# A change to a kernel

A Trainium2 kernel in Tile. Each change is traced through the code before it is run; then its result is given, and at the end why.

## The inputs

From the reference program:

~~~python
D_MODEL = 1024
BATCH = 1
SEQ = 512
DEPTH = 1
DA_HEADS = 8
DA_DH = 64
DA_QK = DA_HEADS * 2 * DA_DH
DA_V = DA_HEADS * 2 * DA_DH
DA_QBLOCK = 128
ROPE_THETA = 10000.0
GDN_HEADS = 8
GDN_DK = 128
GDN_DV = 128
GDN_QK = GDN_HEADS * GDN_DK
GDN_VW = GDN_HEADS * GDN_DV
GDN_CONV_DIM = 2 * GDN_QK + GDN_VW
CONV_K = 5
GDN_CHUNK = 64
N_EXPERTS = 16
EXPERT_FF = 2048
CAP_FACTOR = 2
NORM_EPS = 1e-6
IN_WIDTH = 2 * DA_QK + DA_V + GDN_CONV_DIM + GDN_VW + 4 * GDN_HEADS + 2 * D_MODEL
CHUNK = 64
Q_BLOCK = 128
A_HEADS = 4
A_HEAD_DIM = 128
A_WIDTH = A_HEADS * A_HEAD_DIM
A_KV_RANK = 128
IDX_HEADS = 8
IDX_DIM = 64
TOPK_MAX = 256
B_HEADS = 4
B_KEY_DIM = 128
B_VAL_DIM = 128
B_WIDTH = B_HEADS * B_VAL_DIM
B_FORGET = B_HEADS * B_KEY_DIM
D_MIX = A_WIDTH + B_WIDTH
REL_BUCKETS = 32
REL_MAX_DIST = 256
DEEPNORM_ALPHA = (2.0 * DEPTH) ** 0.25
DEEPNORM_BETA = (8.0 * DEPTH) ** -0.25
LN_EPS = 1e-5
RMS_EPS = 1e-6
D_IN_PROJ = int(sum(n for _, n in _SPLITS))
def setup_inputs(seed=0):
    out = dict(first_inputs(seed))
    for name, value in second_inputs(seed + 1).items():
        if name != "x":
            out[name + "_2"] = value
    return out
def setup_inputs(seed=0):
    import zlib
    import numpy as np
    out = dict(_drawn_inputs(seed))
    spreads = {}
    factors = {'gdn_norm_w': 5.323,
     'lambda_q1': 5.717,
     'lambda_k1': 8.0,
     'subln_w': 4.576,
     'norm2_w': 4.173,
     'norm_f_w': 2.734,
     'w_uk_2': 3.175,
     'kv_norm_g_2': 8.0,
     'rel_bias_2': 8.0,
     'lb_logits_2': 4.594,
     'hgrn_norm_g_2': 5.81,
     'ln_b_2': 2.87}
    for name, (base, spread) in spreads.items():
        noise = np.random.default_rng([zlib.crc32(name.encode()), seed]).standard_normal(out[name].shape)
        drawn = base * np.exp(spread * noise) if base else spread * noise
        out[name] = __import__('jax').numpy.asarray(drawn.astype(out[name].dtype))
    for name, factor in factors.items():
        out[name] = (out[name] * factor).astype(out[name].dtype)
    return out
~~~

## The kernel

This version passes the check below. Parts that the changes do not touch are left out, as marked.

~~~python
import math
from contextlib import ExitStack
import numpy as np
import concourse.bass as bass
import concourse.tile as tile
from concourse import mybir
from concourse._compat import with_exitstack
F32 = mybir.dt.float32
F32R = mybir.dt.float32r
I32 = mybir.dt.int32
AF = mybir.ActivationFunctionType
ALU = mybir.AluOpType
AX = mybir.AxisListType
PSUM = bass.MemoryType.PSUM
S, D = 512, 1024
KD = D // 128
NT = S // 128
EPS = 1e-6
LAMBDA_INIT = 0.8 - 0.6 * math.exp(0.0)
_CONST_COLS = {}
def _constants():
    cols, at = [], 0
    def put(name, a):
        nonlocal at
        a = np.asarray(a, np.float32).reshape(128, -1)
        _CONST_COLS[name] = (at, a.shape[1])
        cols.append(a)
        at += a.shape[1]
# ... lines 29 to 44 left out
    for l, m in enumerate((16, 8, 4, 2, 1)):
        ok = (s_ // (2 * m) == t_ // (2 * m)) & (s_ % (2 * m) < m) & (t_ % (2 * m) >= m)
        lm[:, l] = np.tile(ok, (4, 1))
    put("lmask", lm)
    return np.ascontiguousarray(np.concatenate(cols, 1))
def _buckets():
    rel = np.arange(1024) - 511
    n = np.abs(rel)
    nf = np.maximum(n, 1).astype(np.float32)
    large = 8 + (np.log(nf / np.float32(8)) / np.float32(math.log(256 / 8)) * np.float32(8)).astype(np.int32)
    b = np.where(rel > 0, 16, 0) + np.where(n < 8, n, np.minimum(large, 15))
    return np.ascontiguousarray((b[None, :] == np.arange(32)[:, None]).astype(np.float32))
GATES = (1, 1, 1, 0, 4, 0, 0, 0, 1)
CONST = _constants()
BUCKETS = _buckets()
def build(ctx, tc, a, out, stop=None, dump=None):
    nc = tc.nc
    def bcast_rows(ap, n):
        return bass.AP(tensor=ap.tensor, offset=ap.offset, ap=[[0, 128]] + [[1, n]])
    cp = ctx.enter_context(tc.tile_pool(name="consts", bufs=1))
    cst = cp.tile([128, CONST.shape[1]], F32, name="cst")
    nc.sync.dma_start(cst[:, :128], a["const"][:, :128])
    def C(name):
        o, n = _CONST_COLS[name]
        return cst[:, o:o + n]
    ident, ones = C("ident"), C("ones")
    def power(o, i, e):
        ex = C("neghalf" if e < 0 else "half")
        if len(o.shape) == 3:
            ex = ex[:, :, None]
        nc.gpsimd.tensor_tensor(o, i, ex.to_broadcast(list(o.shape)), op=ALU.pow)
    pre = ctx.enter_context(ExitStack())
    pp = pre.enter_context(tc.tile_pool(name="psum", bufs=2, space=PSUM))
    def bank(tag, bufs=None):
        return pp.tile([128, 512], F32, name="ps_" + tag, tag=tag, bufs={"mm": 3, "ga": 2, "gs": 3}[tag])
    xp = pre.enter_context(tc.tile_pool(name="xp", reuse_waits="tile", bufs=1))
    wp = pre.enter_context(tc.tile_pool(name="wp", reuse_waits="tile", bufs=2))
    hT_hi = xp.tile([128, KD, S], F32R, name="hT_hi")
    hT_lo = xp.tile([128, KD, S], F32R, name="hT_lo")
    colv = cp.tile([128, 128], F32, name="colv")
    cvw = cp.tile([128, 120], F32, name="cvw")
    dtb = cp.tile([128, 2, 8], F32, name="dtb")
    nea = cp.tile([128, 2, 8], F32, name="nea")
    COL = {}
    x_t = a["x"][0].rearrange("(t p) d -> p t d", p=128)
    gp = pre.enter_context(tc.tile_pool(name="gp", reuse_waits="tile", bufs=1))
    ab_ctx = ExitStack()
    ap_ = ab_ctx.enter_context(tc.tile_pool(name="pab", reuse_waits="tile", bufs=1))
    with tc.tile_pool(name="ph", reuse_waits="tile", bufs=2) as hp:
        xts = []
        wraw = ap_.tile([128, KD, 32], F32, name="abraw", bufs=1)
        nc.scalar.dma_start(wraw, a["w_in"][0].rearrange("(k p) n -> p k n", p=128)[:, :, 7168:7200])
        abh = ap_.tile([128, KD, 32], F32R, name="abhi", bufs=1)
        nc.scalar.copy(abh, wraw)
        abl = ap_.tile([128, KD, 32], F32R, name="ablo", bufs=1)
        nc.vector.tensor_sub(abl, wraw, abh.bitcast(F32))
        for t in range(NT):
            xt = hp.tile([128, D], F32, name="xt", bufs=4)
# ... lines 103 to 105 left out
        rows = hp.tile([128, 128], F32, name="rows", bufs=1)
# ... lines 107 to 113 left out
        crow = hp.tile([128, 128], F32, name="crow", bufs=1)
# ... lines 115 to 118 left out
        ps = bank("gs")
        nc.tensor.transpose(ps[:, :128], rows, ident)
        nc.vector.tensor_copy(colv, ps[:, :128])
        st = hp.tile([128, 2, NT], F32, name="st", bufs=1)
        junk = hp.tile([128, D], F32, name="junk", bufs=1)
# ... lines 124 to 136 left out
        ps = bank("ga")
# ... lines 138 to 141 left out
    def dmp(name, ap):
        if dump and name in dump:
            nc.gpsimd.dma_start(dump[name], ap)
# ... lines 145 to 148 left out
    def wblock(src, c0, n=256, lo_on=None):
        raw = wp.tile([128, KD, 256], F32, name="wraw", bufs=2)
        nc.sync.dma_start(raw[:, :, :n], src[:, :, c0:c0 + n])
        hi = wp.tile([128, KD, 256], F32R, name="whi", bufs=2)
        nc.scalar.copy(hi[:, :, :n], raw[:, :, :n])
        lo = wp.tile([128, KD, 256], F32R, name="wlo", bufs=2)
        (lo_on or nc.vector).tensor_sub(lo[:, :, :n], raw[:, :, :n], hi[:, :, :n].bitcast(F32))
        return hi, lo
    def proj_cm(ps, w, m, xhi, xlo):
        hi, lo = w
        for k in range(KD):
            f, l = k == 0, k == KD - 1
            wh, wl = hi[:, k, m * 128:(m + 1) * 128], lo[:, k, m * 128:(m + 1) * 128]
            nc.tensor.matmul(ps, wh, xhi[:, k], start=f, stop=False)
            nc.tensor.matmul(ps, wh, xlo[:, k], start=False, stop=False)
            nc.tensor.matmul(ps, wl, xhi[:, k], start=False, stop=l)
    def proj_tm(ps, w, t, xhi, xlo):
        hi, lo = w
        tt = slice(t * 128, (t + 1) * 128)
        for k in range(KD):
            f, l = k == 0, k == KD - 1
            nc.tensor.matmul(ps, xhi[:, k, tt], hi[:, k], start=f, stop=False)
            nc.tensor.matmul(ps, xhi[:, k, tt], lo[:, k], start=False, stop=False)
            nc.tensor.matmul(ps, xlo[:, k, tt], hi[:, k], start=False, stop=l)
    C_QA, C_KA, C_VA, C_G, C_Z, C_AB, C_GA, C_GG = 0, 1024, 2048, 3072, 6144, 7168, 7200, 8224
    dp = ctx.enter_context(tc.tile_pool(name="dram", bufs=1, space=bass.MemoryType.DRAM))
    d_g = dp.tile([8, 2, S], F32, name="d_g")
    d_b = dp.tile([8, 2, S], F32, name="d_b")
    gcum = gp.tile([128, NT, 2, 8], F32, name="gcum")
    eg = gp.tile([128, NT, 2, 8], F32, name="eg")
    ngc = gp.tile([128, NT, 2, 8], F32, name="ngc")
    gl = gp.tile([128, NT, 2, 8], F32, name="gl")
    ekd = gp.tile([128, NT, 2, 8], F32, name="ekd")
    ps = bank("mm")
# ... lines 183 to 186 left out
    abr = ap_.tile([32, S], F32, name="abr")
    nc.scalar.copy(abr, ps[:32])
    ps = bank("ga")
    for t in range(NT):
        nc.tensor.transpose(ps[:, t * 32:(t + 1) * 32], abr[:, t * 128:(t + 1) * 128], ident[:32, :32])
    ps = ps[:, :128].rearrange("p (t c) -> p t c", t=NT)
    gbt = ap_.tile([128, NT, 32], F32, name="gbt")
    av = ap_.tile([128, NT, 16], F32, name="av")
    t0 = ap_.tile([128, NT, 16], F32, name="t0")
    t1 = ap_.tile([128, NT, 16], F32, name="t1")
    t2 = ap_.tile([128, NT, 16], F32, name="t2")
# ... lines 198 to 202 left out
    nc.scalar.activation(t0, t0, AF.Exp, scale=-1.0)
# ... lines 204 to 211 left out
    grow = ap_.tile([32, NT, 384], F32, name="grow")
    for t in range(NT):
        ps = bank("ga")
# ... lines 215 to 222 left out
    ps = bank("ga")
# ... lines 224 to 236 left out
    d_o = dp.tile([2, 8, 128, NT, 128], F32, name="d_o")
    gdn_ctx = pre.enter_context(ExitStack())
    gdn_close = gdn_ctx.close
    rg = gdn_ctx.enter_context(tc.tile_pool(name="gdn", reuse_waits="tile", bufs=1))
    XFs = []
    for i in range(1):
        t = rg.tile([128, 16, 128], F32, name=f"XF{i}")
        nc.gpsimd.memset(t, 0.0)
        XFs.append(t)
    def conv_silu(ps, tile_no, dst):
        acc = rg.tile([128, S], F32, name="cacc", tag="w512", bufs=3)
        th = rg.tile([128, S], F32, name="cth", tag="w512", bufs=3)
        def wj(j):
            return cvw[:, j * 24 + tile_no:j * 24 + tile_no + 1]
        nc.scalar.activation(acc, ps, AF.Copy, scale=wj(2))
# ... lines 252 to 256 left out
        nc.scalar.activation(th, acc, AF.Tanh, scale=0.5)
        nc.vector.scalar_tensor_tensor(dst, th, 1.0, acc, op0=ALU.add, op1=ALU.mult)
    def gdn(b):
        XF = XFs[0]
        h0 = 2 * b
        qk = [rg.tile([128, 2, S], F32, name="qk", bufs=4) for _ in range(2)]
        ktok = rg.tile([128, 2, NT, 128], F32, name="ktok", bufs=2)
        vtok = rg.tile([128, 2, NT, 128], F32, name="vtok", bufs=2)
        ssq = rg.tile([128, 2, 2, NT], F32, name="ssq", bufs=2)
        d_n = dp.tile([2, 2 * NT, 4, 32, 32], F32, name="d_n", bufs=2)
        d_s = dp.tile([2, S], F32, name="d_s", bufs=2)
        NM, QE = {}, {}
        def channel(w, which, j):
            ps = bank("mm")
            proj_cm(ps, w, j, hT_hi, hT_lo)
            dst = qk[j][:, which]
            conv_silu(ps, which * 8 + h0 + j, dst)
            sq = rg.tile([128, S], F32, name="sq", tag="w512", bufs=3)
            nc.scalar.activation(sq, dst, AF.Square)
            ps = bank("ga")
            for t in range(NT):
                nc.tensor.matmul(ps[:, t:t + 1], sq[:, t * 128:(t + 1) * 128], ones[:, 0:1], start=True, stop=True)
            nc.vector.tensor_scalar(ssq[:, which, j], ps[:, :NT], 4 * EPS, None, op0=ALU.add)
        wk = wblock(w_in, C_G + 1024 + h0 * 128, lo_on=nc.gpsimd)
        for j in range(2):
# ... lines 282 to 286 left out
            N2 = rg.tile([128, 2, NT, 128], F32, name="NM", bufs=3)
            for e in range(2):
                E = QE[e, j] = rg.tile([128, NT, 128], F32, name="E", bufs=8)
                N = NM[e, j] = N2[:, e]
# ... lines 291 to 301 left out
        ssr = rg.tile([8, 128], F32, name="ssr", bufs=2)
        nc.scalar.copy(ssr, pst[:8, :128])
        nc.sync.dma_start(d_s.rearrange("j (t c) -> (j t) c", t=NT), ssr)
        nb = rg.tile([64, 2, 32], F32, name="nb", bufs=2)
# ... lines 306 to 308 left out
        bq = rg.tile([64, 2, 32], F32, name="bq", bufs=2)
# ... lines 310 to 312 left out
        isc = rg.tile([128, 2, NT], F32, name="isc", bufs=2)
# ... lines 314 to 320 left out
        raw = rg.tile([64, 32, 32], F32, name="raw", tag="ppA")
# ... lines 322 to 325 left out
        L = rg.tile([64, 32, 32], F32, name="L", tag="ppB")
        tmp = rg.tile([64, 256], F32, name="tmp")
# ... lines 328 to 331 left out
        X = rg.tile([64, 32, 32], F32, name="X", tag="ppA")
# ... lines 333 to 341 left out
        XT = rg.tile([64, 32, 32], F32, name="XT", tag="ppB")
# ... lines 343 to 353 left out
        for j in range(2):
            ps = bank("mm")
            proj_cm(ps, wv, j, hT_hi, hT_lo)
            vT = rg.tile([128, S], F32, name="vT", tag="w512", bufs=3)
# ... lines 358 to 364 left out
        zs = rg.tile([128, NT, 256], F32, name="zs", bufs=2)
        for t in range(0, NT, 2):
# ... lines 367 to 369 left out
            th = rg.tile([128, 2, 256], F32, name="zth", tag="w512", bufs=3)
            nc.scalar.activation(th, ps, AF.Tanh, scale=0.5)
            nc.vector.scalar_tensor_tensor(zs[:, t:t + 2], th, 1.0, ps, op0=ALU.add, op1=ALU.mult)
        d_f = dp.tile([2, 8, 4, 32, 32], F32, name="d_f", bufs=2)
        d_c = dp.tile([2, 8, 4, 32, 32], F32, name="d_c", bufs=2)
# ... lines 375 to 378 left out
        C64 = rg.tile([128, 16, 64], F32, name="C64")
# ... lines 380 to 386 left out
        B = [slice(32 * k, 32 * k + 32) for k in range(4)]
        Co = [slice(0, 32), slice(32, 64), slice(0, 32), slice(32, 64)]
        ps = bank("gs").rearrange("p (u c) -> p u c", u=8)[:, :, :32]
# ... lines 390 to 394 left out
        TU = rg.tile([128, 8, 32], F32, name="TU")
# ... lines 396 to 411 left out
        H = [slice(0, 64), slice(64, 128)]
        ps = bank("gs").rearrange("p (u c) -> p u c", u=8)
# ... lines 414 to 416 left out
        TU2 = rg.tile([128, 8, 64], F32, name="TU2")
        nc.vector.tensor_copy(TU2, ps)
        ps = bank("gs").rearrange("p (u c) -> p u c", u=8)
# ... lines 420 to 424 left out
        oacc = rg.tile([128, 2, NT, 128], F32, name="oacc")
        St = [[None, None], [None, None]]
        seen = set()
        for s in range(NT):
            for j in range(2):
                for e in range(2):
# ... lines 431 to 437 left out
                    rr = rg.tile([128, 128], F32, name="rr", bufs=4)
# ... lines 439 to 456 left out
                    vn = rg.tile([128, 128], F32, name="vn", bufs=4)
# ... lines 458 to 463 left out
                    if s < NT - 1:
                        kd = rg.tile([128, 128], F32, name="kd", bufs=4)
                        nc.vector.tensor_scalar(kd, ktok[:, j, c], ekd[:, c, e, h:h + 1], None, op0=ALU.mult)
                        nc.tensor.matmul(psx[:, 0:128], kd, vn, start=True, stop=True)
                        Sn = rg.tile([128, 128], F32, name="St", bufs=8)
# ... lines 469 to 474 left out
        ms = rg.tile([128, 3, 2, NT], F32, name="ms", bufs=2)
        ogs = [rg.tile([128, NT, 128], F32, name="og", bufs=2) for _ in range(2)]
# ... lines 477 to 488 left out
    d_gt = dp.tile([2, 8, 128, S], F32, name="d_gt")
    def gates(i, m2_, pool):
        wg = wblock(w_in, (C_GG, C_GA)[i] + 256 * m2_, lo_on=nc.gpsimd)
        for m in range(2):
            pg = bank("mm")
            proj_cm(pg, wg, m, hT_hi, hT_lo)
            th = pool.tile([128, S], F32, name="gth", bufs=1)
            nc.scalar.activation(th, pg, AF.Tanh, scale=0.5)
            nc.sync.dma_start(d_gt[i, 2 * m2_ + m], th)
# ... lines 498 to 500 left out
        for _ in range(GATES[b]):
            gates(*todo.pop(0), rg)
        gdn(b)
    for _ in range(GATES[4]):
# ... lines 505 to 510 left out
    at = atp_ctx.enter_context(tc.tile_pool(name="attn", reuse_waits="tile", bufs=1))
    lam = gp.tile([128, 1], F32, name="lam")
    lv = at.tile([128, 4, 64], F32, name="lv")
    for i, nm in enumerate(("lambda_q1", "lambda_k1", "lambda_q2", "lambda_k2")):
        nc.gpsimd.dma_start(lv[:, i], bcast_rows(a[nm], 64))
    lj = at.tile([128, 2, 64], F32, name="lj")
    ls = at.tile([128, 4], F32, name="ls")
# ... lines 518 to 523 left out
    def rope(dst, ps, t):
        pv = ps.rearrange("p t (g c) -> p t g c", g=4)
        dv = dst.rearrange("p t (g c) -> p t g c", g=4)
        sw = at.tile([128, 2, 4, 64], F32, name="sw", bufs=2)
        for i in range(2):
            cb = cosb[:, t + i, None, :].to_broadcast([128, 4, 64])
            nc.vector.tensor_mul(dv[:, i], pv[:, i], cb)
            for hf in range(2):
                o, q = slice(32 * hf, 32 * hf + 32), slice(32 - 32 * hf, 64 - 32 * hf)
                sb = sinb[:, t + i, None, o].to_broadcast([128, 4, 32])
                nc.vector.tensor_mul(sw[:, i, :, o], pv[:, i, :, q], sb)
        nc.vector.tensor_add(dst, dst, sw.rearrange("p t g c -> p t (g c)"))
    def attention(b):
        wq_, wk_, wv_ = (wblock(w_in, c + 256 * b, lo_on=nc.gpsimd) for c in (C_QA, C_KA, C_VA))
        va = at.tile([128, NT, 256], F32, name="va", bufs=2)
        qr = at.tile([128, NT, 256], F32, name="qr", bufs=2)
        kr = at.tile([128, NT, 256], F32, name="kr", bufs=2)
# ... lines 541 to 549 left out
        for j in range(2):
            qs = at.tile([128, 2, S], F32R, name="qs", bufs=2)
            kh = at.tile([128, 2, S], F32R, name="kh", bufs=2)
            kl = at.tile([128, 2, S], F32R, name="kl", bufs=2)
            HF = (slice(0, 64), slice(64, 128))
# ... lines 555 to 570 left out
            l = at.tile([128, 2, 2, NT], F32, name="l", bufs=2)
            for t in range(NT):
                p = []
                for tt in range(2):
# ... lines 575 to 578 left out
                    mx = at.tile([128, 2], F32, name="mx", bufs=4)
                    nc.vector.reduce_max(mx[:, 0:1], ps, axis=AX.X)
                    nc.vector.tensor_scalar(mx[:, 1:2], mx[:, 0:1], -0.125, None, op0=ALU.mult)
                    e = at.tile([128, S], F32, name="e", bufs=4)
# ... lines 583 to 585 left out
                cf = at.tile([128, 1], F32, name="cf", bufs=4)
# ... lines 587 to 591 left out
                pt = at.tile([128, S], F32, name="pt", bufs=2)
# ... lines 593 to 596 left out
            sq = at.tile([128, NT, 128], F32, name="asq")
            pv = pso.rearrange("p (t c) -> p t c", t=NT)
            nc.scalar.activation(sq, pv, AF.Square)
            m2 = at.tile([128, 2, NT], F32, name="m2", bufs=2)
# ... lines 601 to 605 left out
            oa = at.tile([128, NT, 128], F32, name="oa", bufs=2)
# ... lines 607 to 610 left out
        for _ in range(GATES[5 + b]):
# ... lines 612 to 616 left out
    d_t0 = dp.tile([4, 1024], F32, name="d_t0")
    d_t = dp.tile([4, 128, 1024], F32, name="d_t")
    with tc.tile_pool(name="ptb", reuse_waits="tile", bufs=1) as tb:
        tabT = tb.tile([4, 1024], F32, name="tabT")
        rb = tb.tile([32, 4], F32, name="rb")
        nc.gpsimd.dma_start(rb, a["rel_bias_2"])
        oh = tb.tile([32, 1024], F32, name="oh")
# ... lines 624 to 631 left out
    pj = pre.enter_context(tc.tile_pool(name="pj", reuse_waits="tile", bufs=1))
    def split_T(src, h, w, c):
        hi = pj.tile([128, 8, S], F32R, name="sT_hi") if h == 0 else split_T.t[0]
        lo = pj.tile([128, 8, S], F32R, name="sT_lo") if h == 0 else split_T.t[1]
        split_T.t = (hi, lo)
        ld = pj.tile([128, NT, 128], F32, name="ld", bufs=4)
        nc.sync.dma_start(ld, d_o[src, h])
        ps = bank("ga")
        for t in range(NT):
            nc.tensor.transpose(ps[:, t * 128:(t + 1) * 128], ld[:, t], ident)
        nc.scalar.activation(hi[:, h], ps, AF.Copy, scale=w)
        nc.vector.scalar_tensor_tensor(lo[:, h], ps, w, hi[:, h].bitcast(F32), op0=ALU.mult, op1=ALU.subtract)
    wcol = pj.tile([128, 2], F32, name="wcol")
    nc.vector.tensor_scalar(wcol[:, 0:1], colv[:, COL["gdn_norm_w"]:COL["gdn_norm_w"] + 1], 0.5, None, op0=ALU.mult)
    nc.vector.tensor_scalar(wcol[:, 1:2], colv[:, COL["subln_w"]:COL["subln_w"] + 1], 1.0 - LAMBDA_INIT, None,
                            op0=ALU.mult)
    mg = pj.tile([128, 8, S], F32, name="mg")
    for i, (src, wn) in enumerate(((0, "w_proj_gdn"), (1, "w_proj_attn"))):
# ... lines 650 to 653 left out
        for m2_ in range(4):
            wy = wblock(wsrc, 256 * m2_)
            for m in range(2):
                c = 2 * m2_ + m
                th = pj.tile([128, S], F32, name="gth", bufs=3)
                nc.sync.dma_start(th, d_gt[i, c])
# ... lines 660 to 670 left out
    wsrc = a["w_out"][0].rearrange("(k p) n -> p k n", p=128)
    main_ctx = ctx.enter_context(ExitStack())
    mp = main_ctx.enter_context(tc.tile_pool(name="main", reuse_waits="tile", bufs=1, side="right"))
    x1 = mp.tile([128, NT, D], F32, name="x1")
    nc.sync.dma_start(x1, x_t)
    for m2_ in range(4):
        w = wblock(wsrc, 256 * m2_)
        for t in range(0, NT, 2):
            ps = bank("mm").rearrange("p (t c) -> p t c", t=2)
            proj_tm(ps[:, 0], w, t, mhi, mlo)
            proj_tm(ps[:, 1], w, t + 1, mhi, mlo)
            xv = x1[:, t:t + 2, 256 * m2_:256 * m2_ + 256]
            nc.vector.scalar_tensor_tensor(xv, ps, 0.5, xv, op0=ALU.mult, op1=ALU.add)
    dmp("x1", x1)
    pre.close()
    if stop == "x1":
        return
    NE, CAP, FF = 16, 64, 2048
    moe = ctx.enter_context(ExitStack())
    pm = moe.enter_context(tc.tile_pool(name="pm", bufs=1, space=PSUM))
    ew = moe.enter_context(tc.tile_pool(name="ew", bufs=1, side="right", reuse_waits="tile"))
    mw = moe.enter_context(tc.tile_pool(name="mw", bufs=1, reuse_waits="tile"))
    NW = 10
    def mbank(tag, bufs):
        return pm.tile([128, 512], F32, name="pm_" + tag, tag=tag, bufs=bufs)
    G = mw.tile([128, NT, NE * CAP], F32R, name="G")
    aff = mw.tile([128, NT, NE], F32, name="aff")
    st = mw.tile([128, 4, NT], F32, name="mst")
    with tc.tile_pool(name="rt", bufs=1, reuse_waits="tile") as rt:
        wr = rt.tile([128, KD, NE], F32, name="wr")
        nc.gpsimd.dma_start(wr, a["w_router"][0].rearrange("(k p) e -> p k e", p=128))
        n2 = rt.tile([128, D], F32, name="n2")
        nc.gpsimd.dma_start(n2, bcast_rows(a["norm2_w"], D))
        xT = mw.tile([128, KD, S], F32, name="xT", tag="h2h")
        for k in range(KD):
            ps = mbank("gu", 4)
            for t in range(NT):
                nc.tensor.transpose(ps[:, t * 128:(t + 1) * 128], x1[:, t, k * 128:(k + 1) * 128], ident)
            w = colv[:, COL["norm2_w"] + k:COL["norm2_w"] + k + 1]
            nc.scalar.activation(xT[:, k], ps, AF.Copy, scale=w)
        psl = mbank("sc", 1)
        for t in range(NT):
            for k in range(KD):
                nc.tensor.matmul(psl[:, t * NE:(t + 1) * NE], xT[:, k, t * 128:(t + 1) * 128], wr[:, k],
                                 start=k == 0, stop=k == KD - 1)
        junk = mw.tile([128, NT, D], F32, name="mjunk", tag="h2l")
        for t in range(NT):
            nc.scalar.activation(junk[:, t], x1[:, t], AF.Square, accum_out=st[:, 0, t:t + 1])
        nc.vector.tensor_scalar(st[:, 1], st[:, 0], 1.0 / D, EPS, op0=ALU.mult, op1=ALU.add)
        power(st[:, 2], st[:, 1], -0.5)
        rstd_b = st[:, 2, :].unsqueeze(2).to_broadcast([128, NT, NE])
        lg = rt.tile([128, NT, NE], F32, name="lg")
        nc.vector.tensor_tensor(lg, psl[:, :NT * NE].rearrange("p (t e) -> p t e", t=NT), rstd_b, op=ALU.mult)
        sm = rt.tile([128, 3, NT], F32, name="sm")
        nc.vector.tensor_reduce(sm[:, 0], lg, axis=AX.X, op=ALU.max)
        nc.vector.tensor_tensor(lg, lg, sm[:, 0, :].unsqueeze(2).to_broadcast([128, NT, NE]), op=ALU.subtract)
        nc.scalar.activation(lg, lg, AF.Exp)
        nc.vector.tensor_reduce(sm[:, 1], lg, axis=AX.X, op=ALU.add)
        nc.vector.reciprocal(sm[:, 2], sm[:, 1])
        nc.vector.tensor_tensor(aff, lg, sm[:, 2, :].unsqueeze(2).to_broadcast([128, NT, NE]), op=ALU.mult)
        ps = mbank("sc", 1)
        for t in range(NT):
            nc.tensor.transpose(ps[:NE, t * 128:(t + 1) * 128], aff[:, t], ident)
        wk = rt.tile([NE, S], F32, name="tk")
        nc.vector.tensor_copy(wk, ps[:NE])
        for r in range(CAP // 8):
            m8 = rt.tile([NE, 8], F32, name="m8", bufs=2)
            nc.vector.max(m8, wk)
            nc.vector.match_replace(wk, m8, wk, -1.0)
        msk = rt.tile([NE, S], F32, name="msk")
        slot = rt.tile([NE, S], F32, name="slot")
        nc.vector.tensor_scalar(msk, wk, 0.0, None, op0=ALU.is_lt)
        nc.vector.tensor_tensor_scan(slot, msk, msk, 0.0, op0=ALU.add, op1=ALU.bypass)
        nc.vector.tensor_mul(slot, slot, msk)
        ps = mbank("sc", 1)
        for t in range(NT):
            nc.tensor.transpose(ps[:, t * NE:(t + 1) * NE], slot[:, t * 128:(t + 1) * 128], ident[:NE, :NE])
        sl = rt.tile([128, NT, NE], F32, name="sl")
        nc.vector.tensor_copy(sl, ps[:, :NT * NE].rearrange("p (t e) -> p t e", t=NT))
        for q in range(4):
            for t in range(NT):
                nc.vector.tensor_tensor(G[:, t, q * 256:(q + 1) * 256].rearrange("p (e s) -> p e s", e=4),
                                        C("iota1")[:, None, :].to_broadcast([128, 4, CAP]),
                                        sl[:, t, 4 * q:4 * q + 4].unsqueeze(2).to_broadcast([128, 4, CAP]),
                                        op=ALU.is_equal)
        h2h = mw.tile([128, NT, D], F32R, name="h2h")
        h2l = mw.tile([128, NT, D], F32R, name="h2l")
        for t in range(NT):
            h2 = rt.tile([128, D], F32, name="h2", bufs=1)
            nc.vector.scalar_tensor_tensor(h2, x1[:, t], st[:, 2, t:t + 1], n2, op0=ALU.mult, op1=ALU.mult)
            nc.scalar.copy(h2h[:, t], h2)
            nc.vector.tensor_sub(h2l[:, t], h2, h2h[:, t].bitcast(F32))
# ... lines 763 to 766 left out
    def eload(src):
        t = ew.tile([128] + list(src.shape[1:]), F32, name="ew", tag="ew", bufs=NW)
        nc.sync.dma_start(t, src)
        return t
    xsT = None
    HALF = (slice(0, 64), slice(64, 128))
    n_pairs = 1 if stop == "moe1" else NE // 2
    for p in range(n_pairs):
        if p % 2 == 0:
            xsT = mw.tile([128, KD, 256], F32, name="xsT", bufs=2)
            qc = slice(p * 128, p * 128 + 256)
            for k in range(0, KD, 2):
                ps = mbank("sc", 1)
                for kk in range(2):
                    for t in range(NT):
                        for i, hh in enumerate((h2h, h2l)):
                            nc.tensor.matmul(ps[:, kk * 256:kk * 256 + 256],
                                             hh[:, t, (k + kk) * 128:(k + kk + 1) * 128], G[:, t, qc],
                                             start=t == 0 and i == 0, stop=t == NT - 1 and i == 1)
                nc.vector.tensor_copy(xsT[:, k:k + 2], ps.rearrange("p (k c) -> p k c", k=2))
        xo = (p % 2) * 128
        pc = slice(p * 128, (p + 1) * 128)
        ps = mbank("sc", 1)
        for t in range(NT):
            nc.tensor.transpose(ps[:, t * 128:(t + 1) * 128], G[:, t, pc].bitcast(F32), ident)
        GT = mw.tile([128, S], F32R, name="GT", bufs=2)
        nc.vector.tensor_copy(GT, ps)
        ps = mbank("sc", 1)
        for t in range(NT):
            nc.tensor.matmul(ps[:, :NE], G[:, t, pc].bitcast(F32), aff[:, t], start=t == 0, stop=t == NT - 1)
        tv = mw.tile([128, 1], F32, name="tv", bufs=2)
        for i in range(2):
            nc.vector.tensor_copy(tv[HALF[i]], ps[HALF[i], 2 * p + i:2 * p + i + 1])
        psy = [mbank("y", 2) for _ in range(2)]
        for f in range(FF // 512):
            fs = slice(f * 512, (f + 1) * 512)
            pgu = []
            for nm in ("w_gate", "w_up"):
                ps = mbank("gu", 4)
                for k0 in (0, 4):
                    ws = [eload(wv[nm][2 * p + i, :, k0:k0 + 4, fs]) for i in range(2)]
                    for k in range(4):
                        for i in range(2):
                            nc.tensor.matmul(ps[HALF[i]], xsT[:, k0 + k, xo + 64 * i:xo + 64 * i + 64], ws[i][:, k],
                                             start=k0 + k == 0, stop=k0 + k == KD - 1)
                pgu.append(ps)
            sg = mw.tile([128, 512], F32, name="sg", bufs=2)
            nc.scalar.activation(sg, pgu[0], AF.Silu)
            nc.vector.tensor_mul(sg, sg, pgu[1])
            ps = mbank("tr", 1)
            for c in range(4):
                nc.tensor.transpose(ps[:, c * 128:(c + 1) * 128], sg[:, c * 128:(c + 1) * 128], ident)
            aT = mw.tile([128, 4, 128], F32, name="aT", bufs=2)
            nc.scalar.copy(aT, ps.rearrange("p (c s) -> p c s", c=4))
# ... lines 821 to 828 left out
        yh = mw.tile([128, D], F32R, name="yh", bufs=1)
        yl = mw.tile([128, D], F32R, name="yl", bufs=1)
# ... lines 831 to 846 left out
    ALPHA = 2.0 ** 0.25
    po = ctx.enter_context(ExitStack())
    pq = po.enter_context(tc.tile_pool(name="pq", bufs=1, space=PSUM))
    qx = po.enter_context(tc.tile_pool(name="qx", bufs=1, reuse_waits="tile"))
    def pbank(tag):
        return pq.tile([128, 512], F32, name="pq_" + tag, tag=tag, bufs=1 if tag in ("tr", "o") else 2)
    d_r = dp.tile([NT, 128, D], F32, name="d_r")
    XT4 = [[qx.tile([128, 4, S], F32R, name=f"x2{n}{i}", tag=f"x{n}{i}") for i in range(2)] for n in "hl"]
    def x2(n, k):
        return XT4[n][k // 4][:, k % 4]
    with tc.tile_pool(name="qn", bufs=1, reuse_waits="tile") as qn:
        st = qn.tile([128, 3, NT], F32, name="fst")
        fw = qn.tile([128, D], F32, name="fw")
        nc.scalar.dma_start(fw, bcast_rows(a["norm_f_w"], D))
        nc.scalar.mul(fw, fw, ALPHA)
        for t in range(NT):
            junk = qn.tile([128, D], F32, name="fjunk", bufs=1)
# ... lines 864 to 878 left out
    q2 = po.enter_context(tc.tile_pool(name="q2", bufs=1, reuse_waits="tile"))
    w_in2 = a["w_in_2"][0].rearrange("(k p) n -> p k n", p=128)
    def wsplit(raw, n=2048, lo_on=None):
        hi = qx.tile([128, 2048], F32R, name="w2hi", bufs=2)
        nc.scalar.copy(hi[:, :n], raw[:, :n])
        lo = qx.tile([128, 2048], F32R, name="w2lo", bufs=2)
        (lo_on or nc.gpsimd).tensor_sub(lo[:, :n], raw[:, :n], hi[:, :n].bitcast(F32))
        return hi, lo
    def wblock2(c0, lo_on=None):
        raw = qx.tile([128, 2048], F32, name="w2raw", bufs=2)
        rv = raw.rearrange("p (k n) -> p k n", k=KD)
        if isinstance(c0, tuple):
            for i, c in enumerate(c0):
                nc.sync.dma_start(rv[:, :, 128 * i:128 * i + 128], w_in2[:, :, c:c + 128])
        else:
            nc.sync.dma_start(rv, w_in2[:, :, c0:c0 + 256])
        return [v.rearrange("p (k n) -> p k n", k=KD) for v in wsplit(raw, lo_on=lo_on)]
    def cm2(ps, w, m):
        for k in range(KD):
            f, l = k == 0, k == KD - 1
            wh, wl = (v[:, k, m * 128:(m + 1) * 128] for v in w)
            nc.tensor.matmul(ps, wh, x2(0, k), start=f, stop=False)
            nc.tensor.matmul(ps, wh, x2(1, k), start=False, stop=False)
            nc.tensor.matmul(ps, wl, x2(0, k), start=False, stop=l)
    def tm2(ps, w, t):
        tt = slice(t * 128, (t + 1) * 128)
        for k in range(KD):
            f, l = k == 0, k == KD - 1
            nc.tensor.matmul(ps, x2(0, k)[:, tt], w[0][:, k], start=f, stop=False)
            nc.tensor.matmul(ps, x2(0, k)[:, tt], w[1][:, k], start=False, stop=False)
            nc.tensor.matmul(ps, x2(1, k)[:, tt], w[0][:, k], start=False, stop=l)
    B_Q, B_CKV, B_IQ, B_IK, B_AG, B_BQ, B_BF, B_BI, B_BG = 0, 512, 640, 1152, 1224, 1736, 2248, 2760, 3272
    def cm_block(c0, nb, fn, lo_on=None):
        for i in range(nb // 2):
            w = wblock2(c0 + 256 * i, lo_on)
            for m in range(2):
                ps = pbank("mm")
                cm2(ps, w, m)
                fn(2 * i + m, ps)
    iqs = [q2.tile([128, 4, S], F32R, name="iqs", tag="p8", bufs=3) for _ in range(2)]
    def put_iq(i, ps):
        for hf in range(2):
            p, o = HALF[hf], HALF[1 - hf]
            q, c = iqs[i // 2], 2 * (i % 2) + hf
            nc.scalar.copy(q[p, c], ps[p])
            nc.vector.tensor_sub(q[o, c], ps[p], q[p, c].bitcast(F32))
    ctok = q2.tile([128, NT, 128], F32, name="ctok")
    ikt = q2.tile([128, NT, 128], F32, name="ikt", tag="u", bufs=2)
    iw = q2.tile([128, NT, 8], F32, name="iw")
    w = wblock2((B_CKV, B_IK), nc.vector)
    gkv = q2.tile([128, 128], F32, name="gkv")
    nc.scalar.dma_start(gkv, bcast_rows(a["kv_norm_g_2"], 128))
    cs = q2.tile([128, 3, NT], F32, name="cs")
    for t in range(0, NT, 2):
        ps = pbank("mm").rearrange("p (t c) -> p t c", t=2)
# ... lines 934 to 940 left out
    for t in range(NT):
        junk = q2.tile([128, 128], F32, name="cjunk", bufs=1)
# ... lines 943 to 947 left out
    cT = q2.tile([128, S], F32, name="cT")
    ikh = q2.tile([128, S], F32R, name="ikh")
    ikl = q2.tile([128, S], F32R, name="ikl")
    for src, hi, lo in ((ikt, ikh, ikl), (ctok, cT, None)):
        ps = pbank("a")
# ... lines 953 to 957 left out
    SELB = q2.tile([128, 1280], F32, name="selb")
    SEL = [SELB[:, 64 * t * (t + 1):64 * (t + 1) * (t + 2)] for t in range(NT)]
    nc.gpsimd.memset(SEL[0], 0.0)
    nc.gpsimd.memset(SEL[0][0:64, 64:128], -1e30)
    def score(t):
        nk = (t + 1) * 128
        sc = SEL[t]
        for h in range(8):
# ... lines 966 to 969 left out
            r = q2.tile([128, S], F32, name="relu", tag="y", bufs=3)
# ... lines 971 to 977 left out
    def select(t):
        nk = (t + 1) * 128
        sc = SEL[t]
        for _ in range(16):
            m8 = q2.tile([128, 8], F32, name="pm8", bufs=2)
            nc.vector.max(m8, sc)
            nc.vector.match_replace(sc, m8, sc, -3e38)
        nc.vector.tensor_scalar(sc, sc, -2e38, -1e30, op0=ALU.is_gt, op1=ALU.mult)
    wuv = q2.tile([128, 4, 128], F32, name="wuv")
    nc.scalar.dma_start(wuv, a["w_uv_2"][0].rearrange("h r v -> r h v"))
    qlt = q2.tile([128, 4, S], F32, name="qlt")
    def put_q(h, ps):
        aq = q2.tile([128, S], F32, name="aq", tag="y", bufs=3)
        nc.scalar.copy(aq, ps)
        ps = pbank("mm")
        nc.tensor.matmul(ps, wuk[:, h], aq, start=True, stop=True)
        nc.scalar.activation(qlt[:, h], ps, AF.Copy, scale=128.0 ** -0.5)
    ga = q2.tile([128, 4, S], F32, name="ga")
    def put_silu2(dst):
        def fn(i, ps):
            o = dst(i)
            th = q2.tile([128, S], F32, name="sth", tag="u", bufs=2)
            nc.scalar.activation(th, ps, AF.Tanh, scale=0.5)
            nc.vector.scalar_tensor_tensor(o, th, 1.0, ps, op0=ALU.add, op1=ALU.mult)
        return fn
    def dsa(t):
        nk, nt = (t + 1) * 128, t + 1
        tt = slice(t * 128, (t + 1) * 128)
        if t < 2:
            bm = qx.tile([128, 4, S], F32, name="bm", tag=("xh0", "xl0")[t])
        else:
            bm = q2.tile([128, 4, S], F32, name="bm", tag="p8", bufs=3)
# ... lines 1010 to 1012 left out
        for h in range(4):
            ps = pbank("a")
            nc.tensor.matmul(ps[:, :nk], qlt[:, h, tt], cT[:, :nk], start=True, stop=True)
            L = q2.tile([128, S], F32, name="L2", tag="y", bufs=3)
            mx = q2.tile([128, 4], F32, name="mx2", bufs=4)
# ... lines 1018 to 1027 left out
        ps = pbank("o")
        for c in range(nt):
            nc.tensor.matmul(ps, ctok[:, c], bm[:, :, c * 128:(c + 1) * 128], start=c == 0, stop=c == nt - 1)
        ol = q2.tile([128, 4, 128], F32, name="ol", tag="y", bufs=3)
        nc.scalar.copy(ol, ps.rearrange("p (h q) -> p h q", h=4))
        ps = pbank("tr").rearrange("p (h q) -> p h q", h=4)
        for h in range(4):
            nc.tensor.matmul(ps[:, h], wuv[:, h], ol[:, h], start=True, stop=True)
        oa2 = q2.tile([128, 4, 128], F32, name="oa2", tag="y", bufs=3)
        nc.vector.tensor_tensor(oa2, ps, ga[:, :, tt], op=ALU.mult)
        dh = q2.tile([128, 4, 128], F32R, name="dh", bufs=2)
        dl = q2.tile([128, 4, 128], F32R, name="dl", bufs=2)
        nc.scalar.activation(dh, oa2, AF.Copy, scale=0.5)
        nc.vector.scalar_tensor_tensor(dl, oa2, 0.5, dh.bitcast(F32), op0=ALU.mult, op1=ALU.subtract)
        return dh, dl
    lbr = q2.tile([8, 128], F32, name="lbr")
    nc.scalar.dma_start(lbr, a["lb_logits_2"].rearrange("l (h c) -> (l h) c", c=128))
    ghr = q2.tile([4, 128], F32, name="ghr")
    nc.scalar.dma_start(ghr, a["hgrn_norm_g_2"].rearrange("o (h c) -> (o h) c", c=128))
    ps = pbank("tr")
    nc.tensor.transpose(ps[:, :8], lbr, ident[:8, :8])
    nc.tensor.transpose(ps[:, 8:12], ghr, ident[:4, :4])
    lbc = q2.tile([128, 5, 4], F32, name="lbc")
    nc.vector.tensor_copy(lbc[:, 0:2], ps[:, :8].rearrange("p (l h) -> p l h", l=2))
    ghc = q2.tile([128, 4], F32, name="ghc")
# ... lines 1053 to 1061 left out
    def hd(dct, i, nm):
        dct[i] = q2.tile([128, S], F32, name=nm, bufs=2)
        return dct[i]
    def put_f(i, ps):
        sg = q2.tile([128, S], F32, name="sth", tag="u", bufs=2)
        f = q2.tile([128, S], F32, name="sth", tag="u", bufs=2)
        nc.scalar.activation(sg, ps, AF.Sigmoid)
        nc.vector.tensor_scalar(f, sg, lbc[:, 1, i:i + 1], lbc[:, 0, i:i + 1], op0=ALU.mult, op1=ALU.add)
        nc.vector.tensor_scalar(hd(kb, i, "kb"), f, -1.0, 1.0, op0=ALU.mult, op1=ALU.add)
        nc.scalar.activation(f, f, AF.Ln)
        b = hd(bb, i, "bb")
        for c in range(NT):
            cc = slice(c * 128, (c + 1) * 128)
            nc.vector.tensor_tensor_scan(b[:, cc], ones, f[:, cc], 0.0, op0=ALU.mult, op1=ALU.add)
    def hgrn_in(i):
        eng = nc.vector if i else nc.gpsimd
        cm_block(B_BF + 256 * i, 2, lambda m, ps: put_f(2 * i + m, ps))
        cm_block(B_BQ + 256 * i, 2, put_silu2(lambda m: hd(qb, 2 * i + m, "qb")))
        w = wblock2(B_BI + 256 * i, eng)
        vb[i] = q2.tile([128, NT, 256], F32, name="vb", bufs=1)
        for t in range(0, NT, 2):
            ps = pbank("mm").rearrange("p (t c) -> p t c", t=2)
            tm2(ps[:, 0], w, t)
            tm2(ps[:, 1], w, t + 1)
            nc.scalar.copy(vb[i][:, t:t + 2], ps)
        cm_block(B_BG + 256 * i, 2, put_silu2(lambda m: hd(gbt_, 2 * i + m, "gb2")), eng)
    lm = C("lmask").rearrange("p (l c) -> p l c", l=5)
    scbs = [q2.tile([128, NT, 128], F32, name=f"scb{i}") for i in range(2)]
# ... lines 1090 to 1092 left out
    def hgrn_a(h):
# ... lines 1094 to 1096 left out
        if not hc:
            hc.extend(q2.tile([128, 4, S], F32R, name="hc", tag="p8", bufs=3) for _ in range(2))
        sq = pbank("a").rearrange("p (c t) -> p c t", c=NT)
        for m in (64, 32, 16, 8, 4, 2, 1):
            nb = S // (2 * m)
            W = q2.tile([128, nb, 2, m], F32, name="W", tag="w", bufs=5)
# ... lines 1103 to 1128 left out
        tm = q2.tile([128, NT, 5, 32], F32, name="tm", bufs=1)
# ... lines 1130 to 1133 left out
        ts = q2.tile([128, NT, 32], F32, name="ts", bufs=1)
# ... lines 1135 to 1138 left out
    def hgrn_b(h):
# ... lines 1140 to 1143 left out
        dq = q2.tile([128, S], F32, name="W", tag="x", bufs=3)
# ... lines 1145 to 1148 left out
        dg = q2.tile([128, NT], F32, name="dg", bufs=2)
        nc.vector.tensor_copy(dg, psd[:, :NT])
        qi = q2.tile([128, S], F32, name="W", tag="x", bufs=3)
        nc.scalar.activation(qi, bv, AF.Exp)
        el = q2.tile([128, NT], F32, name="el", bufs=2)
        nc.vector.tensor_copy(el, qi.rearrange("p (c s) -> p c s", c=NT)[:, :, 127])
        nc.gpsimd.tensor_mul(qi, qi, qv)
        ko = q2.tile([128, NT, 128], F32, name="W", tag="x", bufs=3)
# ... lines 1157 to 1159 left out
        ps = pbank("tr")
        for c in range(NT - 1):
            nc.tensor.transpose(ps[:, c * 128:(c + 1) * 128], ko[:, c], ident)
        kt = q2.tile([128, NT - 1, 128], F32, name="kt", bufs=1)
# ... lines 1164 to 1166 left out
        for c in range(NT):
# ... lines 1168 to 1171 left out
            if c < NT - 1:
                ps = pbank("b")
                nc.tensor.matmul(ps[:, :128], kt[:, c], v, start=True, stop=True)
                Sn = q2.tile([128, 128], F32, name="hS", bufs=2)
# ... lines 1176 to 1180 left out
        ob = q2.tile([128, NT, 128], F32, name="ob", tag="x", bufs=3)
# ... lines 1182 to 1184 left out
        hs = q2.tile([128, 3, NT], F32, name="hs", bufs=2)
        for c in range(NT):
            junk = q2.tile([128, 128], F32, name="cjunk", bufs=1)
# ... lines 1188 to 1191 left out
        ps = pbank("tr")
        for c in range(NT):
            nc.tensor.transpose(ps[:, c * 128:(c + 1) * 128], ob[:, c], ident)
        og2 = q2.tile([128, S], F32, name="W", tag="x", bufs=3)
# ... lines 1196 to 1206 left out
    wuk = q2.tile([128, 4, 128], F32, name="wuk", tag="y", bufs=3)
# ... lines 1208 to 1220 left out
    def wo_half(k0, lo_on=None):
        out_ = []
        for n in range(2):
            raw = qx.tile([128, 2048], F32, name="w2raw", bufs=2)
            nc.sync.dma_start(raw.rearrange("p (k n) -> p k n", k=4), w_o[:, k0:k0 + 4, n * 512:(n + 1) * 512])
            out_.append([v.rearrange("p (k n) -> p k n", k=4) for v in wsplit(raw, lo_on=lo_on)])
        return out_
    def wo_mm(ps, xh, xl, w):
        for k in range(4):
            f, l = k == 0, k == 3
            nc.tensor.matmul(ps, xh[:, k], w[0][:, k], start=f, stop=False)
            nc.tensor.matmul(ps, xh[:, k], w[1][:, k], start=False, stop=False)
            nc.tensor.matmul(ps, xl[:, k], w[0][:, k], start=False, stop=l)
    res = {}
    for t in range(NT):
        if t % 2 == 0:
            r2 = qx.tile([128, 2, D], F32, name="res", tag=("xh1", "xl1")[t // 2])
# ... lines 1238 to 1248 left out
    lg = qx.tile([128, 2, D], F32, name="lng", tag="w2raw", bufs=2)
    for i, nm in enumerate(("ln_g_2", "ln_b_2")):
        nc.sync.dma_start(lg[:, i], bcast_rows(a[nm], D))
    for t in (3, 2, 1, 0):
        dh, dl = dd[t] if t in dd else dsa(t)
        r = res[t]
        bs = q2.tile([128, 2, 6], F32, name="bs", bufs=2)
# ... lines 1256 to 1261 left out
        mv = q2.tile([128, 4], F32, name="mv", bufs=2)
# ... lines 1263 to 1269 left out
_INS = ["x", "norm1_w", "w_in", "conv_w", "a_log_fwd", "dt_bias_fwd", "a_log_bwd", "dt_bias_bwd", "gdn_norm_w",
# ... lines 1271 to 1274 left out
def kernel_body(ctx, tc, aps, out):
    build(ctx, tc, aps, out)
def kernel(**inputs):
# ... lines 1278 to 1281 left out
    for name in _INS + ["const", "buckets"]:
# ... lines 1283 to 1286 left out
        aps[name] = nc.dram_tensor(key, arr.shape, mybir.dt.from_np(arr.dtype), kind="ExternalInput").ap()
    out = nc.dram_tensor("out_0_dram", (1, S, D), F32, kind="ExternalOutput").ap()
# ... lines 1289 to 1293 left out
~~~

## The check

Each version is built for the chip and then run in the instruction-level simulator with its race detector on. The run must end, and the outputs must be finite and agree with the reference within bounds. A version can fail by a data race, a semaphore race, a deadlock, NaN or inf, wrong values, a read of memory that it has not written, or a refusal by the build. The simulator fills memory that was never written with NaN and refuses most reads of bytes that still belong to an earlier tile. Tile gives a tile its slot at its first write; tiles of one tag take their slots in the order in which the code first writes them, while other ready work may be reordered; a deadlock over slots is found when the kernel is built.

## Change 1, to the kernel above

~~~diff
--- before.py
+++ after.py
@@ -673,6 +673,11 @@
     mp = main_ctx.enter_context(tc.tile_pool(name="main", reuse_waits="tile", bufs=1, side="right"))
     x1 = mp.tile([128, NT, D], F32, name="x1")
     nc.sync.dma_start(x1, x_t)
+    NE, CAP, FF = 16, 64, 2048
+    wr = pj.tile([128, KD, NE], F32, name="wr")
+    nc.scalar.dma_start(wr, a["w_router"][0].rearrange("(k p) e -> p k e", p=128))
+    sqs = pj.tile([128, NT, 4], F32, name="sqs")
+    psl = bank("gs")
     for m2_ in range(4):
         w = wblock(wsrc, 256 * m2_)
         for t in range(0, NT, 2):
@@ -681,13 +686,34 @@
             proj_tm(ps[:, 1], w, t + 1, mhi, mlo)
             xv = x1[:, t:t + 2, 256 * m2_:256 * m2_ + 256]
             nc.vector.scalar_tensor_tensor(xv, ps, 0.5, xv, op0=ALU.mult, op1=ALU.add)
+            for i in range(2):
+                junk = pj.tile([128, 256], F32, name="mjunk", bufs=1)
+                nc.scalar.activation(junk, xv[:, i], AF.Square, accum_out=sqs[:, t + i, m2_:m2_ + 1])
+        for k in (2 * m2_, 2 * m2_ + 1):
+            ps = bank("ga")
+            for t in range(NT):
+                nc.tensor.transpose(ps[:, t * 128:(t + 1) * 128], x1[:, t, k * 128:(k + 1) * 128], ident)
+            xT = pj.tile([128, S], F32, name="xT", bufs=2)
+            nc.scalar.activation(xT, ps, AF.Copy, scale=colv[:, COL["norm2_w"] + k:COL["norm2_w"] + k + 1])
+            nc.tensor.matmul(psl[:NE], wr[:, k], xT, start=k == 0, stop=k == KD - 1)
+    st = mp.tile([128, 4, NT], F32, name="mst")
+    lg = mp.tile([128, NT, NE], F32, name="lg")
+    nc.vector.tensor_reduce(st[:, 0], sqs, axis=AX.X, op=ALU.add)
+    nc.vector.tensor_scalar(st[:, 1], st[:, 0], 1.0 / D, EPS, op0=ALU.mult, op1=ALU.add)
+    power(st[:, 2], st[:, 1], -0.5)
+    lgT = pj.tile([NE, S], F32, name="lgT")
+    nc.vector.tensor_copy(lgT, psl[:NE])
+    ps = bank("gs")
+    for t in range(NT):
+        nc.tensor.transpose(ps[:, t * NE:(t + 1) * NE], lgT[:, t * 128:(t + 1) * 128], ident[:NE, :NE])
+    nc.vector.tensor_tensor(lg, ps[:, :NT * NE].rearrange("p (t e) -> p t e", t=NT),
+                            st[:, 2, :].unsqueeze(2).to_broadcast([128, NT, NE]), op=ALU.mult)
     dmp("x1", x1)
     pre.close()
     if stop == "x1":
         return
-    NE, CAP, FF = 16, 64, 2048
     moe = ctx.enter_context(ExitStack())
-    pm = moe.enter_context(tc.tile_pool(name="pm", bufs=1, space=PSUM))
+    pm = moe.enter_context(tc.tile_pool(name="pm", bufs=1, space=PSUM, reuse_waits="tile"))
     ew = moe.enter_context(tc.tile_pool(name="ew", bufs=1, side="right", reuse_waits="tile"))
     mw = moe.enter_context(tc.tile_pool(name="mw", bufs=1, reuse_waits="tile"))
     NW = 10
@@ -695,32 +721,7 @@
         return pm.tile([128, 512], F32, name="pm_" + tag, tag=tag, bufs=bufs)
     G = mw.tile([128, NT, NE * CAP], F32R, name="G")
     aff = mw.tile([128, NT, NE], F32, name="aff")
-    st = mw.tile([128, 4, NT], F32, name="mst")
     with tc.tile_pool(name="rt", bufs=1, reuse_waits="tile") as rt:
-        wr = rt.tile([128, KD, NE], F32, name="wr")
-        nc.gpsimd.dma_start(wr, a["w_router"][0].rearrange("(k p) e -> p k e", p=128))
-        n2 = rt.tile([128, D], F32, name="n2")
-        nc.gpsimd.dma_start(n2, bcast_rows(a["norm2_w"], D))
-        xT = mw.tile([128, KD, S], F32, name="xT", tag="h2h")
-        for k in range(KD):
-            ps = mbank("gu", 4)
-            for t in range(NT):
-                nc.tensor.transpose(ps[:, t * 128:(t + 1) * 128], x1[:, t, k * 128:(k + 1) * 128], ident)
-            w = colv[:, COL["norm2_w"] + k:COL["norm2_w"] + k + 1]
-            nc.scalar.activation(xT[:, k], ps, AF.Copy, scale=w)
-        psl = mbank("sc", 1)
-        for t in range(NT):
-            for k in range(KD):
-                nc.tensor.matmul(psl[:, t * NE:(t + 1) * NE], xT[:, k, t * 128:(t + 1) * 128], wr[:, k],
-                                 start=k == 0, stop=k == KD - 1)
-        junk = mw.tile([128, NT, D], F32, name="mjunk", tag="h2l")
-        for t in range(NT):
-            nc.scalar.activation(junk[:, t], x1[:, t], AF.Square, accum_out=st[:, 0, t:t + 1])
-        nc.vector.tensor_scalar(st[:, 1], st[:, 0], 1.0 / D, EPS, op0=ALU.mult, op1=ALU.add)
-        power(st[:, 2], st[:, 1], -0.5)
-        rstd_b = st[:, 2, :].unsqueeze(2).to_broadcast([128, NT, NE])
-        lg = rt.tile([128, NT, NE], F32, name="lg")
-        nc.vector.tensor_tensor(lg, psl[:, :NT * NE].rearrange("p (t e) -> p t e", t=NT), rstd_b, op=ALU.mult)
         sm = rt.tile([128, 3, NT], F32, name="sm")
         nc.vector.tensor_reduce(sm[:, 0], lg, axis=AX.X, op=ALU.max)
         nc.vector.tensor_tensor(lg, lg, sm[:, 0, :].unsqueeze(2).to_broadcast([128, NT, NE]), op=ALU.subtract)
@@ -728,6 +729,10 @@
         nc.vector.tensor_reduce(sm[:, 1], lg, axis=AX.X, op=ALU.add)
         nc.vector.reciprocal(sm[:, 2], sm[:, 1])
         nc.vector.tensor_tensor(aff, lg, sm[:, 2, :].unsqueeze(2).to_broadcast([128, NT, NE]), op=ALU.mult)
+        h2h = mw.tile([128, NT, D], F32R, name="h2h")
+        h2l = mw.tile([128, NT, D], F32R, name="h2l")
+        for t in range(NT):
+            nc.scalar.activation(h2h[:, t], x1[:, t], AF.Copy, scale=st[:, 2, t:t + 1])
         ps = mbank("sc", 1)
         for t in range(NT):
             nc.tensor.transpose(ps[:NE, t * 128:(t + 1) * 128], aff[:, t], ident)
@@ -737,6 +742,9 @@
             m8 = rt.tile([NE, 8], F32, name="m8", bufs=2)
             nc.vector.max(m8, wk)
             nc.vector.match_replace(wk, m8, wk, -1.0)
+        for t in range(NT):
+            nc.vector.scalar_tensor_tensor(h2l[:, t], x1[:, t], st[:, 2, t:t + 1], h2h[:, t].bitcast(F32),
+                                           op0=ALU.mult, op1=ALU.subtract)
         msk = rt.tile([NE, S], F32, name="msk")
         slot = rt.tile([NE, S], F32, name="slot")
         nc.vector.tensor_scalar(msk, wk, 0.0, None, op0=ALU.is_lt)
@@ -753,13 +761,6 @@
                                         C("iota1")[:, None, :].to_broadcast([128, 4, CAP]),
                                         sl[:, t, 4 * q:4 * q + 4].unsqueeze(2).to_broadcast([128, 4, CAP]),
                                         op=ALU.is_equal)
-        h2h = mw.tile([128, NT, D], F32R, name="h2h")
-        h2l = mw.tile([128, NT, D], F32R, name="h2l")
-        for t in range(NT):
-            h2 = rt.tile([128, D], F32, name="h2", bufs=1)
-            nc.vector.scalar_tensor_tensor(h2, x1[:, t], st[:, 2, t:t + 1], n2, op0=ALU.mult, op1=ALU.mult)
-            nc.scalar.copy(h2h[:, t], h2)
-            nc.vector.tensor_sub(h2l[:, t], h2, h2h[:, t].bitcast(F32))
     dmp("aff", aff)
     dmp("G", G.bitcast(F32))
     wv = {n: a[n][0].rearrange("e (k p) f -> e p k f", p=128) for n in ("w_gate", "w_up")}
@@ -783,7 +784,9 @@
                             nc.tensor.matmul(ps[:, kk * 256:kk * 256 + 256],
                                              hh[:, t, (k + kk) * 128:(k + kk + 1) * 128], G[:, t, qc],
                                              start=t == 0 and i == 0, stop=t == NT - 1 and i == 1)
-                nc.vector.tensor_copy(xsT[:, k:k + 2], ps.rearrange("p (k c) -> p k c", k=2))
+                for kk in range(2):
+                    c = COL["norm2_w"] + k + kk
+                    nc.scalar.activation(xsT[:, k + kk], ps[:, kk * 256:kk * 256 + 256], AF.Copy, scale=colv[:, c:c + 1])
         xo = (p % 2) * 128
         pc = slice(p * 128, (p + 1) * 128)
         ps = mbank("sc", 1)
~~~

### Trace

1. Hunks in order.
   - a: `NE, CAP, FF` moves up. `wr` [128,8,16] and `sqs` [128,4,4] are made in `pj`, with `wr` loaded on the scalar queue. `psl = bank("gs")`.
   - b: the x1 loop gains a Square into `mjunk` with `accum_out` to `sqs`. Per `m2_` there are two blocks k of transposes into `bank("ga")`, a scaled copy into `xT` (bufs=2), and a matmul into `psl[:NE]`.
   - c: after the loop come `st` and `lg` in `mp`, the reduce, `power`, `lgT`, four transposes into a second "gs" tile and the multiply into `lg`. `pm` gains `reuse_waits="tile"`.
   - d: the old router block, including `n2`, and the tiles tagged "h2h" and "h2l" for `xT` and `mjunk` go away.
   - e: `h2h` and `h2l` are made earlier, without norm2_w.
   - f: the `xsT` copy becomes two ScalarE copies scaled by `colv`.

2. Names first. `NE` is needed by `wr`, `lg`, `lgT` and `psl[:NE]`, and the moved line stands before all of them. `CAP` and `FF` are used only later. Inside the `m2_` loop, `w` must stay the weight pair for `proj_tm`; the new block passes the `colv` slice directly and does not rebind `w`. `ps` and `t` are rebound only after the t loop ends, and the next trip assigns them again. `n2` and `h2` have no remaining printed reader.

3. Do the transposes read finished columns of `x1`? Trip `m2_`=0: t=0 writes x1[:,0:2,0:256] and t=2 writes x1[:,2:4,0:256]. Then k=0 reads columns 0:128 and k=1 reads 128:256, for all four t. Trip 2: columns 512:768 are written, k=4 and 5 read 512:768. Trip 3: columns 768:1024, k=6 and 7. Each read follows its writer in the code, and Tile derives the dependencies from the access history. The initial DMA of x_t fills all of `x1` first. The inputs are right.

4. Squares: `xv[:, i]` is [128,256], as is `junk`. The column is `sqs[:, t + i, m2_:m2_ + 1]`; t in {0,2}, i in {0,1}, m2_ in 0..3 gives 16 distinct columns, all of `sqs`. The reduce over X takes [128,4,4] to `st[:, 0]` [128,4]. No unwritten element is read, and the sum covers 4×256 = 1024 columns, as the 1/D expects. `mjunk` with one buffer is never read; successive tiles only queue on ScalarE.

5. Accumulation in `psl`: does anything clear its bits between trips? The group runs k=0..7 with `start=k == 0`, `stop=k == KD - 1`, spread over four trips. The Trainium skill's PSUM page says a `first_mm` clears the whole 2 KiB bank in the quadrants written. In between, the projections use "mm" banks and the transposes "ga" banks. No other "gs" tile is created until after the loop. `psl` therefore keeps its own bank, and its chain is undisturbed.

6. Slots of PSUM: mm 3 + ga 2 + gs 3 = 8 banks, unchanged. `psl` gets its slot at its first write, the k=0 matmul. Each earlier gs tile is finished by its copies, and the second new gs tile takes another of three slots. The "ga" rotation: transposes, then the activation that reads them, then release; k=2 reuses k=0's bank after that activation. `xT` has two buffers, and its reader is the following matmul. No operation waits on a later one, so a cycle does not form.

7. Shapes of the router matmul: stationary `wr[:, k]` [128,16], moving `xT` [128,512], output [16,512] fp32: exactly 2 KiB, one bank. Both operands are F32. `lgT` [16,512] copies `psl[:NE]`. Each transpose takes [16,128] with `ident[:16, :16]` to [128,16] at columns t*16, and the read is `ps[:, :64]` viewed as (4,16). `lg` takes one PSUM input and one SBUF broadcast, within VectorE's limit of one PSUM tensor. `power` runs on GpSimd with SBUF operands only. The operands are legal.

8. Mathematics of the logits: sum over d of x·norm2_w·wr, then times rstd, as in the removed block, where `xT` also carried norm2_w and `lg` was scaled by `rstd_b`. The operand roles are swapped, which transposes the result; step 7 undoes that. Only fp32 rounding differs.

9. `h2h` and `h2l`: the old pair split x·rstd·norm2_w. The new pair is hi = round(x·rstd) and lo = x·rstd − hi, by `op0=ALU.mult, op1=ALU.subtract` with in1 `h2h[:, t].bitcast(F32)`. All four t are written in each before the gather. norm2_w is per column d. The gather's output partition is d within block k+kk, so a per-partition scale `colv[:, c:c + 1]` with c = COL + k + kk is the right factor. At k=0: blocks 0 and 1 take columns 0:256 and 256:512 of `ps`; at k=6: blocks 6 and 7. `xsT` has all eight blocks. Apart from the making of `h2l` itself, every printed consumer of `h2h` and `h2l` is that gather, so the weight is applied exactly once.

10. Is `colv` still alive there? It belongs to `cp`, entered on `ctx`, not `pre`. `st` and `lg` are in `mp`, on the right side and under `main_ctx`, so `pre.close()` does not free them. `wr`, `sqs`, `lgT` and `xT` are in `pj` under `pre`, and their last reads precede the close. `lg` is then reduced and rewritten in place in the `rt` block; it was written completely by the multiply.

11. Removed tag sharing: the tiles `xT` and `mjunk` that held "h2h" and "h2l" are gone, so `h2h` and `h2l` now use those tags alone. Issuing the `h2l` operations before `msk` adds no dependency on `wk`. `rt` loses `wr`, `n2`, `h2` and `lg`. `pj` grows by 512 + 64 + 1024 + 4096 + 2048 = 7744 bytes per partition and `mp` by 320; the total cannot be formed for certain from the printed lines, since lines 650 to 653 and 660 to 670 are left out. In sight are roughly 62 KiB of `pj`, 48 of `wp`, 32 of `xp` and 16 of `x1`, which leaves room below 208 KiB unless unseen tiles are large.

12. `pm` with `reuse_waits="tile"`: may its first bank write overtake a reader of the old pools' banks? The last readers of `pp` banks are the STT into `x1`, the activation into `xT`, the copy of `psl`, and the multiply into `lg`. The first `pm` write is `mbank("sc", 1)` for the transposes of `aff`, which depends on `lg`, hence on the last gs reader. The gather and later banks are behind `G`, which depends on that chain; "gu" needs `xsT`. `h2h` also needs `x1`. So data dependence already orders the new writers behind the old readers, whatever the option relaxes.

13. Weighing. No data, slot, shape or scale error followed from any step. What remains is SBUF growth beside unseen tiles, a rounding change at a top-64 boundary, and the option on a PSUM pool. The riskiest new access is `psl` accumulating across four trips, closed by the absence of any other `bank("gs")` in the loop. Left out in part: kernel and the tail of the expert loop. The forecast is that the version passes.

Verdict before the run: it passes the check (chance of passing: 84 in 100).

### Result

The version passed the check.

## Why change 1 passed

A near version deadlocked:

~~~text
DeadlockException: Deadlock detected!
Tile ps_gs_8026 (needed by I-8151, InstMatmult from kernel.py::699) is waiting for a slot of tag 'gs' of pool 'psum' (bufs=3); all of that tag's slots are held by ps_gs_8023, ps_gs_8024, ps_gs_8025.
Tile xT_8282 (needed by I-8283, InstActivation from kernel.py::697) is waiting for a slot of tag 'xT' (without tag= or offset=, a tile's tag is its name) of pool 'pj' (bufs=2); all of that tag's slots are held by xT_8146, xT_8157.
Tile ps_ga_8413 (needed by I-8414, InstMatmult from kernel.py::695) is waiting for a slot of tag 'ga' of pool 'psum' (bufs=2); all of that tag's slots are held by ps_ga_8277, ps_ga_8288.
[cut]
~~~

From that version to this one:

~~~diff
--- before.py
+++ after.py
@@ -678,5 +678,5 @@
     nc.scalar.dma_start(wr, a["w_router"][0].rearrange("(k p) e -> p k e", p=128))
     sqs = pj.tile([128, NT, 4], F32, name="sqs")
-    psl = [bank("gs") for _ in range(NT)]
+    psl = bank("gs")
     for m2_ in range(4):
         w = wblock(wsrc, 256 * m2_)
@@ -696,7 +696,5 @@
             xT = pj.tile([128, S], F32, name="xT", bufs=2)
             nc.scalar.activation(xT, ps, AF.Copy, scale=colv[:, COL["norm2_w"] + k:COL["norm2_w"] + k + 1])
-            for t in range(NT):
-                nc.tensor.matmul(psl[t][:, :NE], xT[:, t * 128:(t + 1) * 128], wr[:, k],
-                                 start=k == 0, stop=k == KD - 1)
+            nc.tensor.matmul(psl[:NE], wr[:, k], xT, start=k == 0, stop=k == KD - 1)
     st = mp.tile([128, 4, NT], F32, name="mst")
     lg = mp.tile([128, NT, NE], F32, name="lg")
@@ -704,6 +702,11 @@
     nc.vector.tensor_scalar(st[:, 1], st[:, 0], 1.0 / D, EPS, op0=ALU.mult, op1=ALU.add)
     power(st[:, 2], st[:, 1], -0.5)
+    lgT = pj.tile([NE, S], F32, name="lgT")
+    nc.vector.tensor_copy(lgT, psl[:NE])
+    ps = bank("gs")
     for t in range(NT):
-        nc.vector.tensor_scalar(lg[:, t], psl[t][:, :NE], st[:, 2, t:t + 1], None, op0=ALU.mult)
+        nc.tensor.transpose(ps[:, t * NE:(t + 1) * NE], lgT[:, t * 128:(t + 1) * 128], ident[:NE, :NE])
+    nc.vector.tensor_tensor(lg, ps[:, :NT * NE].rearrange("p (t e) -> p t e", t=NT),
+                            st[:, 2, :].unsqueeze(2).to_broadcast([128, NT, NE]), op=ALU.mult)
     dmp("x1", x1)
     pre.close()
~~~

The place that could most easily have broken is the router's accumulator, which stays open across the whole `m2_` loop. Tag "gs" has three slots (`"gs": 3`). The version that passes makes one tile, `psl = bank("gs")`, accumulates all eight k into it with `nc.tensor.matmul(psl[:NE], wr[:, k], xT, start=k == 0, stop=k == KD - 1)`, and makes the second "gs" tile only after the loop. At most two of these new tiles need a slot.

The near version made `[bank("gs") for _ in range(NT)]`, four tiles for three slots. Each is first written at k=0 and not finished until k=7, then read after the loop. The message shows this: `ps_gs_8026` waits while `ps_gs_8023`, `ps_gs_8024` and `ps_gs_8025` hold every slot. The fourth matmul of k=0 cannot start, nor can that of k=1; both still have to read their `xT` tiles, so the two `xT` slots stay held, k=2 gets none, and the other three cannot finish. The waits on `xT` and 'ga' follow likely from that: the pending matmuls keep the `xT` tiles held, and with no free `xT` slot the activations cannot run, so the transposes' banks stay held.

Swapping the operands puts all 512 tokens in one [16,512] fp32 output, exactly one 2 KiB bank, so one slot suffices. The rule, that a tile needs a free slot of its tag, comes from the message; the count from the code.

On a chip. No chip run of this version is shown, and a pass in the simulator leaves that open.

The trace in hindsight. The forecast was right. Step 6 decided it: one long-lived "gs" tile plus one after the loop, against three slots; step 5 supports it with a private bank, and step 7 recounts the output as one bank. Recounted, 512 + 64 + 1024 + 4096 + 2048 = 7744 and `mp` grows by 64 + 256 = 320 bytes, both right.

Step 11 says that `h2h` and `h2l` "now use those tags alone": that holds in the printed lines, yet lines 763 to 766, 821 to 828 and 831 to 846 are left out, so for those it is a guess. Its space estimate also rested on the left-out lines 650 to 653 and 660 to 670; the pass settles that doubt, and the doubts on rounding and on `reuse_waits` for `pm`, in the simulator only.

To carry over. When a change keeps PSUM accumulators open across a loop, count the tiles of that tag that are live at once, from first write to last read, against the tag's slots; four open accumulators in three slots deadlock when the kernel is built if the three that hold the slots cannot finish while the fourth waits.
